# A change to a kernel

A Trainium2 kernel in Tile. Each change is traced through the code before it is run; then its result is given, and at the end why.

## The inputs

From the reference program:

~~~python
D_MODEL = 1024
BATCH = 1
SEQ = 2048
DEPTH = 1
MIX_WIDTH = D_MODEL
HG_WIDTH = MIX_WIDTH // 2
HG_HEAD_DIM = 128
HG_HEADS = HG_WIDTH // HG_HEAD_DIM
HG_EXPAND = 128
HG_FDIM = HG_HEADS * HG_EXPAND
HG_CHUNK = 64
ATT_WIDTH = MIX_WIDTH - HG_WIDTH
ATT_HEAD_DIM = 64
ATT_HEADS = ATT_WIDTH // ATT_HEAD_DIM
DILATED_PAIRS = ((128, 1), (512, 4), (2048, 16))
ATT_BLOCK = 128
D_FF = ((8 * D_MODEL + 3 * 256 - 1) // (3 * 256)) * 256
RMS_EPS = 1e-6
IN_SIZES = (HG_FDIM, HG_FDIM, HG_WIDTH, HG_WIDTH, ATT_WIDTH, ATT_WIDTH, ATT_WIDTH)
IN_WIDTH = HG_FDIM * 2 + HG_WIDTH * 2 + ATT_WIDTH * 3
kernel_name = 'hybrid_hgrn2_dilated_attn_adaln_block'
_first_inputs = setup_inputs
_narrow_inputs = setup_inputs
_drawn_inputs = setup_inputs
def setup_inputs(seed: int = 0) -> dict:
    key = jax.random.key(seed)
    ks = jax.random.split(key, 14)
    def nrm(k, shape, scale):
        return jax.random.normal(k, shape, jnp.float32) * scale
    return {
        'x': nrm(ks[0], (BATCH, SEQ, D_MODEL), 1.0),
        'c': nrm(ks[1], (BATCH, D_MODEL), 1.0),
        'w_ada': nrm(ks[2], (DEPTH, D_MODEL, 6 * D_MODEL), D_MODEL ** -0.5),
        'b_ada': nrm(ks[3], (DEPTH, 6 * D_MODEL), 0.01),
        'norm1_g': 1.0 + nrm(ks[4], (DEPTH, D_MODEL), 0.01),
        'w_in': nrm(ks[5], (DEPTH, D_MODEL, IN_WIDTH), D_MODEL ** -0.5),
        'hg_lb_logits': nrm(ks[6], (DEPTH + 1, HG_FDIM), 0.1),
        'hg_onorm_g': 1.0 + nrm(ks[7], (DEPTH, HG_HEAD_DIM), 0.01),
        'att_onorm_g': 1.0 + nrm(ks[8], (DEPTH, ATT_WIDTH), 0.01),
        'w_out': nrm(ks[9], (DEPTH, MIX_WIDTH, D_MODEL), MIX_WIDTH ** -0.5),
        'norm2_g': 1.0 + nrm(ks[10], (DEPTH, D_MODEL), 0.01),
        'w_gate_up': nrm(ks[11], (DEPTH, D_MODEL, 2 * D_FF), D_MODEL ** -0.5),
        'w_down': nrm(ks[12], (DEPTH, D_FF, D_MODEL), D_FF ** -0.5),
        'final_g': 1.0 + nrm(ks[13], (D_MODEL,), 0.01),
    }
def setup_inputs(seed=0):
    import zlib
    import numpy as np
    out = dict(_first_inputs(seed))
    spreads = {}
    factors = {'b_ada': 3.473,
     'norm1_g': 8.0,
     'hg_lb_logits': 8.0,
     'hg_onorm_g': 8.0,
     'att_onorm_g': 8.0,
     'norm2_g': 8.0,
     'final_g': 5.576}
    for name, (base, spread) in spreads.items():
        noise = np.random.default_rng([zlib.crc32(name.encode()), seed]).standard_normal(out[name].shape)
        drawn = base * np.exp(spread * noise) if base else spread * noise
        out[name] = jnp.asarray(drawn.astype(out[name].dtype))
    for name, factor in factors.items():
        out[name] = (out[name] * factor).astype(out[name].dtype)
    return out
def setup_inputs(seed=0):
    out = dict(_narrow_inputs(seed))
    wider = {'hg_onorm_g': 4.74, 'att_onorm_g': 12.0, 'norm2_g': 5.31, 'final_g': 6.38}
    for name, times in wider.items():
        mean = out[name].mean()
        out[name] = (mean + times * (out[name] - mean)).astype(out[name].dtype)
    return out
def setup_inputs(seed=0):
    import zlib
    import numpy as np
    out = dict(_drawn_inputs(seed))
    spreads = {}
    factors = {}
    for name, (base, spread) in spreads.items():
        noise = np.random.default_rng([zlib.crc32(name.encode()), seed]).standard_normal(out[name].shape)
        drawn = base * np.exp(spread * noise) if base else spread * noise
        out[name] = jnp.asarray(drawn.astype(out[name].dtype))
    for name, factor in factors.items():
        out[name] = (out[name] * factor).astype(out[name].dtype)
    return out
~~~

## The kernel

This version passes the check below. Parts that the changes do not touch are left out, as marked.

~~~python
import itertools
from contextlib import ExitStack, nullcontext
import numpy as np
import concourse.bass as bass
import concourse.tile as tile
from concourse import mybir
from concourse._compat import with_exitstack
F32 = mybir.dt.float32
F32R = mybir.dt.float32r
U32 = mybir.dt.uint32
BF16 = mybir.dt.bfloat16
AF = mybir.ActivationFunctionType
ALU = mybir.AluOpType
PSUM = bass.MemoryType.PSUM
DRAM = bass.MemoryType.DRAM
P = 128
S = 2048
D = 1024
KT = D // P
# ... lines 20 to 25 left out
CH = 512
NCH = S // CH
T = 344
BLK = [(0, 344), (344, 344), (688, 344), (1032, 344), (1376, 336), (1712, 336)]
# ... lines 30 to 35 left out
V_C, V_B, V_G1, V_G2, V_GF, V_L0, V_L1, V_ON, V_AG = 0, 8, 56, 64, 72, 80, 84, 88, 89
V_END = 93
@with_exitstack
def hybrid_block(ctx, tc, xT, small, cst, w_ada, w_ft, w_tk, w_out, w_gu, w_dn, out):
    nc = tc.nc
    act, dve, pool, pe = nc.scalar, nc.vector, nc.gpsimd, nc.tensor
    const = ctx.enter_context(tc.tile_pool(name="const", bufs=1))
    dram = ctx.enter_context(tc.tile_pool(name="dram", bufs=1, space=DRAM))
    act.preload_act_table_set("natural_log_exp_and_others")
    sm = const.tile([P, V_END], F32, name="sm")
    nc.sync.dma_start(out=sm, in_=small)
    mods = const.tile([P, 48], F32, name="mods")
    gs1 = const.tile([P, 8], F32, name="gs1")
    gs2 = const.tile([P, 8], F32, name="gs2")
    eps = const.tile([P, 1], F32, name="eps")
    pool.memset(eps, EPS)
    ones = const.tile([P, P], F32, name="ones")
    pool.memset(ones, 1.0)
    lb = const.tile([P, 4], F32, name="lb")
# ... lines 55 to 62 stand in the diff
        raw = wp.tile([P, 1024], F32, name="wraw", tag="wraw", bufs=raw_bufs)
        nc.sync.dma_start(out=raw, in_=src)
        hi = wp.tile([P, 1024], F32R, name="whi", tag="whi")
        lo = wp.tile([P, 1024], F32R, name="wlo", tag="wlo")
        act.copy(hi, raw)
        tt(lo_eng or pool, lo, raw, hi.bitcast(F32), ALU.subtract)
        return hi, lo
    def rstd_of(psum, dst, n):
        act.activation(dst, psum, AF.Ln, bias=eps, scale=1.0 / n)
        act.activation(dst, dst, AF.Exp, scale=-0.5)
    def ada_sums(pl, cact, gs, bufs, psum, chains=1):
        w = pl.tile([P, 2, 8, P], F32, name="adaw", tag="adaw", bufs=bufs)
        acc = [pl.tile([P, 2, P], F32, name="adaacc", tag="adaacc", bufs=2 * chains) for _ in range(chains)]
        for j, g in enumerate(gs):
            nc.sync.dma_start(out=w[:, j].rearrange("p k c -> p (k c)"), in_=w_ada[g])
        for k in range(8):
            a = acc[k % chains]
            if k < chains:
                dve.tensor_scalar(a, w[:, :, k, :], cact[:, k:k + 1], None, ALU.mult)
            else:
                dve.scalar_tensor_tensor(a, w[:, :, k, :], cact[:, k:k + 1], a, ALU.mult, ALU.add)
        ps = psum()
        for j, a in [(j, a) for j in range(2) for a in range(chains)]:
            pe.matmul(ps[:, j:j + 1], acc[a][:, j, :], ones[:, 0:1], start=j + a == 0, stop=j + a == chains,
                      skip_group_check=True)
        return ps
    def ada_pair(pl, pp, cact, g, bufs):
        ps = ada_sums(pl, cact, (g, g + 1), bufs, lambda: pp.tile([P, CH], F32, name="psM", tag="psM", bufs=1))
# ... lines 91 to 98 left out
    LAST = [15, 3, 0]
    def maxima_steps(qs, kh, mc, ca, psum, junk_tile):
        for lo in range(0, 48, 2):
            ps = psum().rearrange("p (z k) -> p z k", z=2)
            for z in range(2):
# ... lines 104 to 108 left out
                pe.matmul(o, by[br](qs)[:, r, qb], by[br](kh)[:, r, ks], start=z == 0, stop=z == 1,
                          skip_group_check=True)
# ... lines 111 to 125 left out
        mr, m, mh = tiles()
# ... lines 127 to 134 left out
    early = {}
    heads = {}
    def open_attention():
        cc = cq = cqx.enter_context(tc.tile_pool(name="cq", bufs=1, side="right", reuse_waits="tile"))
# ... lines 139 to 165 left out
    SLOTS = (0, 1, 2, 0, 1, 0, 1, 2)
    def prep(hd):
        cq, slot = early["cq"], SLOTS[hd]
# ... lines 169 to 173 left out
        pr, a = hd // 2, slice((hd % 2) * 64, (hd % 2) * 64 + 64)
        for dst, src in ((t["qs"][0:64], qk_d[pr][0]), (t["kh"][0:64], qk_d[4 + pr][0]),
                         (t["qs"][64:128], qk_d[pr][1]), (t["kh"][64:128], qk_d[4 + pr][0])):
            nc.sync.dma_start(out=dst.bitcast(F32), in_=src[a, :])
    def prep_x(hd, slot):
        pr, a = hd // 2, slice((hd % 2) * 64, (hd % 2) * 64 + 64)
        heads[hd]["qx"], heads[hd]["kl"] = slot
        for dst, src in ((slot[0][0:64], qk_d[pr][0]), (slot[1][0:64], qk_d[4 + pr][1])):
            nc.sync.dma_start(out=dst.bitcast(F32), in_=src[a, :])
    def prep_v(hd, br, slot):
        src = v_d[:, hd].rearrange("s z d -> s (z d)")
        dst = slot[:, :, 0:128].bitcast(F32)
        if br == 0:
            nc.sync.dma_start(out=dst, in_=src.rearrange("(j p) d -> p j d", p=P))
        elif br == 1:
            src = src.rearrange("(n p r) d -> p r n d", p=P, r=4)
            for r in range(4):
                nc.sync.dma_start(out=dst[:, 4 * r:4 * r + 4, :], in_=src[:, r])
        else:
            nc.sync.dma_start(out=dst, in_=src.rearrange("(p i) d -> p i d", i=16))
        heads[hd]["v"][br] = slot
    def maxima(hd, psum):
        t = heads[hd]
        yield from maxima_steps(t["qs"], t["kh"], t["mc"], early["consts"][0], psum,
                            lambda: early["cq"].tile([P, 256], F32, name="junk", tag="junk", bufs=2))
    def combine(hd, psum):
        cq = early["cq"]
        combine_max(hd, heads[hd]["mc"], early["consts"][1], psum, lambda: (
            cq.tile([16, 2, P], F32, name="mr", tag="mr", bufs=2), cq.tile([16, P], F32, name="mm", tag="mm", bufs=2),
            cq.tile([16, 2, P], F32R, name="mh", tag="mh", bufs=2)))
# ... lines 204 to 280 stand in the diff
        nc.scalar.dma_start(out=cs, in_=cst[:, 0:C_ATT])
        rst = cp.tile([P, 512], F32, name="rst")
        nc.scalar.dma_start(out=rst, in_=cst[:, C_RST:C_RST + 512])
        ident = cs[:, C_ID:C_ID + P]
        xp = ab.enter_context(tc.tile_pool(name="xp", bufs=1))
        wp = ab.enter_context(tc.tile_pool(name="wp", bufs=2))
        pp = ab.enter_context(tc.tile_pool(name="ppab", bufs=1, space=PSUM))
        cact = cp.tile([P, 8], F32, name="cact")
        c_in = sm[:, V_C:V_C + 8]
        dve.tensor_scalar(cact, c_in, -87.0, None, ALU.max)
        act.activation(cact, cact, AF.Exp, scale=-1.0)
        dve.tensor_scalar(cact, cact, 1.0, None, ALU.add)
        dve.reciprocal(cact, cact)
        tt(dve, cact, cact, c_in, ALU.mult)
        e0 = cp.tile([P, 4], F32, name="e0")
        e1 = cp.tile([P, 4], F32, name="e1")
        mx = cp.tile([P, 4], F32, name="mx")
        l0, l1 = sm[:, V_L0:V_L0 + 4], sm[:, V_L1:V_L1 + 4]
        tt(dve, mx, l0, l1, ALU.max)
        tt(dve, e0, l0, mx, ALU.subtract)
        tt(dve, e1, l1, mx, ALU.subtract)
# ... lines 302 to 307 left out
        hp = ab.enter_context(tc.tile_pool(name="hp", bufs=2))
# ... lines 309 to 315 left out
        def x_stats(c, xs=None):
            ssq = xp.tile([P, CH], F32, name="ssq", tag="ssq", bufs=1)
            for k in range(KT):
# ... lines 319 to 322 left out
                sq = xp.tile([P, CH], F32, name="sq", tag="sq", bufs=2)
# ... lines 324 to 327 left out
            rstd_x[c] = xp.tile([P, CH], F32, name="rstd", tag="rstd", bufs=2)
# ... lines 329 to 354 left out
        with tc.tile_pool(name="ada0", bufs=2) as pl:
# ... lines 356 to 387 left out
        hw = hwx.enter_context(tc.tile_pool(name="hw", bufs=2, side="right", reuse_waits="tile"))
# ... lines 389 to 451 left out
        def hg_project(half, hd, js=(0, 1, 2), xs=None):
# ... lines 453 to 461 left out
        def hg_mix(hd, c, x):
# ... lines 463 to 519 left out
            for n in range(4):
                ts = slice(n * P, (n + 1) * P)
                vn = v[:, n, hd * P:(hd + 1) * P]
                if states[hd] is not None:
                    pe.matmul(o_ps[:, ts], states[hd], q[:, ts], start=n == 0, stop=False, skip_group_check=True)
                pe.matmul(o_ps[:, ts], vn, sc[:, ts], start=n == 0 and states[hd] is None, stop=n == 3,
                          skip_group_check=True)
                if c == NCH - 1 and n == 3:
                    break
                u = pp.tile([P, CH], F32, name="psM", tag="psM", bufs=1)
# ... lines 530 to 532 left out
                    dve.tensor_copy(new, u[:, 0:P])
                else:
                    dve.scalar_tensor_tensor(new, states[hd], eb[:, n * P + 127:n * P + 128], u[:, 0:P],
                                             ALU.mult, ALU.add)
                states[hd] = new
            sq = T("hd", 2)
            act.activation(sq, o_ps, AF.Square)
            ss = pp.tile([P, CH], F32, name="psM", tag="psM", bufs=1)
            pe.matmul(ss, ones, sq, start=True, stop=True)
            rs = T("hd", 2)
            rstd_of(ss, rs, P)
# ... lines 544 to 550 stand in the diff
                token_major(0, 0, (0,))
                first = hg_project(0, 0, (0, 1))
                token_major(0, 0, (1,))
            else:
                token_major(half, 0)
            prev = None
            for hd in range(HG_HEADS):
                xs = hg_project(half, hd, (2,), first) if first and hd == 0 else hg_project(half, hd)
                if prev:
                    for c, x in prev[1].items():
                        hg_mix(prev[0], c, x)
                prev = hd, xs
            return prev
        def first_maxima():
            tags = itertools.cycle(("psL", "psO", "psM"))
            def psum():
                tag = next(tags)
                return pp.tile([P, CH], F32, name=tag, tag=tag, bufs=1)
            hwx.close()
            open_attention()
            for _ in maxima(0, psum):
                pass
            combine(0, psum)
        for half in range(2):
# ... lines 575 to 577 left out
            last = hg_half(half)
# ... lines 579 to 593 left out
    with ax:
        ap = ax.enter_context(tc.tile_pool(name="ap", bufs=1, reuse_waits="tile"))
# ... lines 596 to 598 left out
        for dst, src in zip((mt2, idb2), masks[0]):
# ... lines 600 to 603 left out
        pp = ax.enter_context(tc.tile_pool(name="ppat", bufs=1, space=PSUM, reuse_waits="tile"))
        ORDER, ORDER_7 = (0, 1, 2), (1, 2, 0)
        ATT, FIN, PRE, LAG, NEXT, START, STEPS, LOAD_V = 5, 2, 12, 4, 12, 2, 2, (15, 19, 23)
# ... lines 607 to 609 left out
        def at(delay, f):
            queue.setdefault(now[0] + delay, []).append(f)
        def put_v(hd, i):
            prep_v(hd, (ORDER_7 if hd == 7 else ORDER)[i], vslots[(3 * hd + i) % 4])
        def psS():
            return pp.tile([P, CH], F32, name="psS", tag="psS", bufs=3)
        def branch_steps(hd):
            t = heads[hd]
            mt, idb = masks[hd > 0]
            order = ORDER if hd < 7 else ORDER_7
# ... lines 620 to 627 left out
            def values(grp, ph, pl):
                br = grp[0][0]
                v = t["v"][br]
                for z, (br, r, n) in enumerate(grp):
# ... lines 632 to 634 left out
                    pieces = [(q0, 0, w)] if q0 % CH + w <= CH else [(q0, 0, P), (q0 + P, P, P)]
                    for g0, off, ww in pieces:
                        bk = g0 // CH
                        o = o_bank(bk)[:, g0 % CH:g0 % CH + ww]
                        end = bi % 4 == 3 and off == 0
                        for i, (cols_, mv) in enumerate((((64, 192), ph), ((0, 64), ph), ((64, 192), pl))):
                            pe.matmul(o[0:cols_[1] - cols_[0]], v[:, bi, cols_[0]:cols_[1]], mv[:, z, off:off + ww],
                                      start=not started[bk], stop=end and i == 2, skip_group_check=True)
                            started[bk] = True
                        if end:
                            evac.append((br, bk, o_ps.pop(bk)))
                            if br == order[0]:
                                drain()
            def drain():
                for br, bk, src in evac:
                    if br == 0:
                        dst = acc[:, bk * CH:(bk + 1) * CH]
                    elif br == 1:
                        dst = by[1](acc)[:, bk, :]
                    else:
                        dst = acc.rearrange("p (m r) -> p r m", r=16)[:, 4 * bk:4 * bk + 4, :]
                        src = src.rearrange("p (r m) -> p r m", r=4)
                    if br == order[0]:
                        act.copy(dst, src)
                    else:
                        tt(dve, dst, src, dst, ALU.add)
# ... lines 661 to 668 stand in the diff
                grp = blocks[lo:lo + 2]
                br = grp[0][0]
                ps = pp.tile([P, 2, 256], F32, name="psT", tag="psT", bufs=3)
                wid = 256 if br < 2 else P
                mixed_w = br < 2 and grp[1][2] == LAST[br]
                for z, (br, r, n) in enumerate(grp):
                    w = P if n == LAST[br] else 256
                    kb = slice(n * P, (n + 1) * P)
                    qv = slice(n * P, n * P + w)
                    o = ps[:, z, 0:w]
                    pe.matmul(o, by[br](t["kh"])[:, r, kb], by[br](t["qs"])[:, r, qv], start=z == 0, stop=False,
                              skip_group_check=True)
                    pe.matmul(o, by[br](t["kl"])[:, r, kb], by[br](t["qx"])[:, r, qv], start=False, stop=False,
                              skip_group_check=True)
                    if mixed_w:
                        pe.matmul(o, idb, mt[:, 0:w], start=False, stop=z == 1, skip_group_check=True)
                if not mixed_w:
                    pe.matmul(ps[:, :, 0:wid], idb, mt[:, 0:wid].unsqueeze(1).broadcast_to([P, 2, wid]),
                              start=False, stop=True, skip_group_check=True)
# ... lines 688 to 690 left out
                last = grp[1][2] == LAST[br]
                if br < 2 and not last:
                    parts = [(slice(0, 2), 256)]
                elif br < 2:
                    parts = [(slice(0, 1), 256), (slice(1, 2), P)]
                else:
                    parts = [(slice(0, 2), P)]
                for zs, w in parts:
                    act.activation(p[:, zs, 0:w], ps[:, zs, 0:w], AF.Exp)
                for zs, w in parts:
                    act.copy(ph[:, zs, 0:w], p[:, zs, 0:w])
                def low(parts=parts, p=p, ph=ph, pl=pl, eng=pool if lo // 2 in (POOL_LOW, POOL_LOW_7)[hd == 7] else dve):
                    for zs, w in parts:
                        tt(eng, pl[:, zs, 0:w], p[:, zs, 0:w], ph[:, zs, 0:w].bitcast(F32), ALU.subtract)
                at(1, low)
                at(LAG, lambda grp=grp, ph=ph, pl=pl: values(grp, ph, pl))
                at(LAG + 1, drain)
                yield
            if hd < 7:
                for c in range(NCH):
                    at(LAG + 1 + FIN * c, lambda c=c: finish_head(hd, c))
        def finish_head(hd, c):
            pr, a = hd // 2, (hd % 2) * 64
            acc = heads[hd]["acc"]
            rows = slice(a, a + 64)
            cc = slice(c * CH, (c + 1) * CH)
            rl = ap.tile([64, CH], F32, name="rl", tag="rl", bufs=4)
            act.activation(rl, acc[64:128, cc], AF.Ln)
# ... lines 719 to 725 stand in the diff
        prep(1)
        for hd in range(8):
            after = {} if hd else {1: [lambda: put_v(0, 1)], 2: [lambda: put_v(0, 2)]}
            if hd < 7:
                ms = maxima(hd + 1, psS)
                after[0] = [lambda: prep_x(hd + 1, qks[(hd + 1) % 2])]
                if hd and SLOTS[hd + 1] == SLOTS[hd - 1]:
                    after[0].insert(0, lambda: prep(hd + 1))
                if hd < 6 and SLOTS[hd + 2] != SLOTS[hd]:
                    after.setdefault(NEXT, []).append(lambda: prep(hd + 2))
                for i in range(24):
                    after.setdefault(START + int(i / STEPS), []).append(lambda: next(ms))
                after.setdefault(START + int(24 / STEPS), []).extend([lambda: combine(hd + 1, psS)])
# ... lines 739 to 756 stand in the diff
                for f in after.get(i, []):
                    f()
                for f in queue.pop(now[0], []):
                    f()
                now[0] += 1
# ... lines 762 to 837 stand in the diff
                res.append(a_tile(n))
                late.append(lambda: two_parts(dst, si))
                dst = res[-1]
            p11 = psG(n)
            product(p11, parts(b11), h["11"])
            act.copy(e[0], p11)
            with tc.issue_after(pace[0]) if pace else nullcontext():
                tt(dve, t1, b12, b11, ALU.subtract)
                tt(dve, t2, b22, t1, ALU.subtract)
            p5 = psG(n)
            product(p5, parts(t1), h["S1"])
            p6 = psG(n)
            product(p6, parts(t2), h["S2"])
            tt(dve, e[0], e[0], p6, ALU.add)
            tt(dve, b12, b22, b12, ALU.subtract)
            p7 = psG(n)
            product(p7, parts(b12), h["S3"])
            pace[:] = [tt(dve, e[1], e[0], p7, ALU.add).ins]
            tt(dve, e[2], e[1], p5, ALU.add)
            product(p11, parts(b21), h["12"], start=False)
            act.activation(e[3], p11, AF.Silu)
            tt(dve, b11, t2, b21, ALU.subtract)
            p4 = psG(n)
            product(p4, parts(b11), h["22"])
            tt(dve, e[1], e[1], p4, ALU.subtract)
            silu[:] = [act.activation(e[1], e[1], AF.Silu).ins]
            product(p5, parts(b22), h["S4"], start=False)
            tt(dve, e[0], e[0], p5, ALU.add)
            finish(e[3], e[0])
            finish(e[1], e[2])
            if not wait:
# ... lines 869 to 875 stand in the diff
                    wd[jh] = split(w_dn[g, jh])
                return wd[jh]
            order = [(j, i) for i in range(2) for j in range(8)] if then else \
                [(j, i) for j in range(8) for i in range(2)]
            for step, (j, i) in enumerate(order):
# ... lines 881 to 887 stand in the diff
                    ahi, alo = acts[z][i]
                    pe.matmul(ps, w[z][0][:, ws], ahi, start=z == 0, stop=False)
                    pe.matmul(ps, w[z][0][:, ws], alo, start=False, stop=False)
                    pe.matmul(ps, w[z][1][:, ws], ahi, start=False, stop=z == 1)
# ... lines 892 to 967 stand in the diff
    s, t = np.arange(P)[:, None], np.arange(P)[None, :]
    for lv in range(7):
        h = 1 << lv
        m = (s // (2 * h) == t // (2 * h)) & (s % (2 * h) < h) & (t % (2 * h) >= h)
        if lv == 0:
            m |= s == t
        c[:, C_MASK + lv * P:C_MASK + (lv + 1) * P] = m
    q, k = s, np.arange(256)[None, :]
    d = 128 + q - k
    c[:, C_ATT:C_ATT + 256] = np.where((d >= 0) & (d <= 128), 0.0, NEG)
# ... lines 978 to 981 left out
def cols(v):
    return np.asarray(v).reshape(-1, P).T
def ktiles(w, width):
    w = np.asarray(w)
    k, n = w.shape
    return w.reshape(k // P, P, n // width, width).transpose(2, 1, 0, 3).reshape(n // width, P, -1)
def kernel(**inputs):
# ... lines 989 to 1003 left out
        "w_out": ktiles(a["w_out"][0], P),
# ... lines 1005 to 1008 left out
    feed, args = {}, []
    for name, v in arrays.items():
        v = np.ascontiguousarray(v)
        feed[f"in_{name}"] = v
        args.append(nc.dram_tensor(f"in_{name}", v.shape, F32, kind="ExternalInput").ap())
    args.append(nc.dram_tensor("out_y", (P, 8, S), F32, kind="ExternalOutput").ap())
# ... lines 1015 to 1019 left out
~~~

## The check

Each version is built for the chip and then run in the instruction-level simulator with its race detector on. The run must end, and the outputs must be finite and agree with the reference within bounds. A version can fail by a data race, a semaphore race, a deadlock, NaN or inf, wrong values, a read of memory that it has not written, or a refusal by the build. The simulator fills memory that was never written with NaN and refuses most reads of bytes that still belong to an earlier tile. Tile gives a tile its slot at its first write; tiles of one tag take their slots in the order in which the code first writes them, while other ready work may be reordered; a deadlock over slots is found when the kernel is built. The race detector takes semaphore waits and drains, with what follows from them, as order. Queue order serves between TensorE's matmuls and transposes, except in the row-tile case below; on another engine it does not order a compute instruction's write after an earlier compute instruction's read, whatever the distance. It also counts as data races, when nothing orders them, two engines on one PSUM bank and 32-partition quadrant, reads included; two matmuls from different row tiles of one tiling mode into one bank and quadrant; and two Pool instructions in which different Q7 cores both read or both write the same 16 partitions, the cores being counted from each operand's start partition. A wait on an engine's compute instruction covers its earlier compute instructions. Most reads of SBUF or PSUM bytes last written under another tensor's name are refused, padding included.

## Change 1, to the kernel above

~~~diff
--- before.py
+++ after.py
@@ -55,8 +55,9 @@
     oml = const.tile([P, 4], F32, name="oml")
     qk_d = [[dram.tile([P, S], F32, name=f"qk_d{t}_{z}") for z in range(2)] for t in range(8)]
     v_d = dram.tile([S, 8, 2, 64], F32, name="v_d")
-    hg_d = [dram.tile([P, S], F32, name=f"hg_d{t}") for t in range(4)]
-    at_d = [dram.tile([P, S], F32, name=f"at_d{t}") for t in range(4)]
+    hg_d, at_d = [[[dram.tile([P, CH], F32, name=f"{nm}{t}_{c}") for c in range(NCH)] for t in range(4)]
+                  for nm in ("hg_d", "at_d")]
+    x2_d, h2_d = [[dram.tile([P, KT, CH], F32, name=f"{nm}{c}") for c in range(NCH)] for nm in ("x2_d", "h2_d")]
     def tt(eng, o, a, b, op):
         return eng.tensor_tensor(o, a, b, op)
     def split_w(wp, src, raw_bufs=2, lo_eng=None):
@@ -204,77 +205,62 @@
         for z in range(2):
             nc.sync.dma_start(out=heads[hd]["qx"][64 + 32 * z:65 + 32 * z, :].bitcast(F32),
                               in_=mn_d[hd][z:z + 1, :])
-    cx = ExitStack()
+    cx, wr = ExitStack(), ExitStack()
     cpool, silu = {}, []
-    def c_pool(name, **kw):
-        cpool[name] = cx.enter_context(tc.tile_pool(name=name, bufs=1, reuse_waits="tile", **kw))
+    def c_pool(name, stack=cx, **kw):
+        cpool[name] = stack.enter_context(tc.tile_pool(name=name, bufs=1, reuse_waits="tile", **kw))
         return cpool[name]
     def slot(m, n):
-        hp = cpool[{"11": "hp_1", "12": "hp_1", "S2": "hp_2", "S3": "hp_2"}.get(m, "hp_3")]
-        hi, lo = [hp.tile([P, 4, T], F32R, name=nm, tag=nm + m) for nm in ("chi", "clo")]
+        hi, lo = [cpool["hp"].tile([P, 4, T], F32R, name=nm, tag=nm + m) for nm in ("chi", "clo")]
         return [(hi[:, k, 0:n], lo[:, k, 0:n]) for k in range(4)]
+    def half_of(name):
+        t = cpool[name].tile([P, 2, 4, CH], F32R, name="mx", tag="mx")
+        return [(t[:, 0, k, :], t[:, 1, k, :]) for k in range(4)]
     def raw_w(src):
         raw = cpool["wp"].tile([P, 512], F32, name="wraw", tag="wraw", bufs=7)
         nc.sync.dma_start(out=raw, in_=src)
         return raw
-    def parts(raw, copy=act.copy):
+    def parts(raw, copy=act.copy, eng=pool):
         hi = cpool["wp"].tile([P, 512], F32R, name="whi", tag="whi", bufs=6)
         lo = cpool["wp"].tile([P, 512], F32R, name="wlo", tag="wlo", bufs=6)
         copy(hi, raw)
-        tt(pool, lo, raw, hi.bitcast(F32), ALU.subtract)
+        tt(eng, lo, raw, hi.bitcast(F32), ALU.subtract)
         return hi, lo
-    def split(src):
-        return [parts(raw_w(src[:, z * 512:(z + 1) * 512])) for z in range(2)]
-    def load_mix(src, n):
-        raw = cpool["wk_m"].tile([P, T], F32, name="mraw", tag="mraw", bufs=4)[:, 0:n]
+    def split(src, eng=pool):
+        return [parts(raw_w(src[:, z * 512:(z + 1) * 512]), eng=eng) for z in range(2)]
+    def load_mix(src):
+        raw = cpool["mr"].tile([P, CH], F32, name="mraw", tag="mraw", bufs=6)
         nc.sync.dma_start(out=raw, in_=src)
         return raw
     def two_parts(dst, src, eng=dve, copy=act.copy):
         hi, lo = dst
         copy(hi, src)
         tt(eng, lo, src, hi.bitcast(F32), ALU.subtract)
-    def mix_hg(b, h):
-        t0, n = BLK[b]
-        for k in range(4):
-            two_parts(h[k], load_mix(hg_d[k][:, t0:t0 + n], n))
-    def scratch(name, n, bufs=1):
-        return cpool["wk_m" if name in ("ssq", "sq", "rstd") else "wkc"].tile([P, T], F32, name=name, tag=name, bufs=bufs)[:, 0:n]
-    def rstds_from(ssqs, n, width, tag="rstd", load=False):
-        pss = []
-        for ssq in ssqs:
-            pss.append(cpool["pp_n"].tile([P, CH], F32, name="nps", tag="nps", bufs=1)[:, 0:n])
-            pe.matmul(pss[-1], ones, ssq, start=True, stop=True)
-        rstds = [scratch(tag, n, 2) for _ in ssqs]
-        if load:
-            with tc.issue_after(silu[0]):
-                tc.keep_in_program_order(act.preload_act_table_set("natural_log_exp_and_others"))
-        for rstd, ps in zip(rstds, pss):
-            i = act.activation(rstd, ps, AF.Ln, bias=eps, scale=1.0 / width)
-            if load:
-                tc.keep_in_program_order(i)
-        for rstd in rstds:
-            act.activation(rstd, rstd, AF.Exp, scale=-0.5)
-        return rstds
-    def add_square(box, src, n):
+    def norm_sum(ssq, n):
+        ps = cpool["pp_n"].tile([P, CH], F32, name="nps", tag="nps", bufs=1)[:, 0:n]
+        pe.matmul(ps, ones, ssq, start=True, stop=True)
+        return ps
+    def add_square(box, src, tile_of):
         if "ssq" not in box:
-            box["ssq"] = scratch("ssq", n, 2)
+            box["ssq"] = tile_of("ssq")
             act.activation(box["ssq"], src, AF.Square)
         else:
-            sq = scratch("sq", n, 2)
+            sq = tile_of("sq")
             act.activation(sq, src, AF.Square)
             tt(dve, box["ssq"], box["ssq"], sq, ALU.add)
-    def att_stats(b, load=False):
-        t0, n = BLK[b]
-        box, raws = {}, [load_mix(at_d[k][:, t0:t0 + n], n) for k in range(4)]
-        def squares():
-            for raw in raws:
-                add_square(box, raw, n)
-            return lambda: (raws, rstds_from([box["ssq"]], n, 512, load=load)[0])
-        return squares
-    def mix_att(h, raws, rstd):
+    def mix_tile(name):
+        return cpool["mr"].tile([P, CH], F32, name="a" + name, tag="a" + name, bufs=2 if name == "sq" else 1)
+    def att_squares(raws):
+        box = {}
+        for raw in raws:
+            add_square(box, raw, mix_tile)
+        return box["ssq"]
+    def att_half(dst, raws, ssq):
+        rstd = mix_tile("sq")
+        rstd_of(norm_sum(ssq, CH), rstd, 512)
         for k, raw in enumerate(raws):
             dve.scalar_tensor_tensor(raw, raw, sm[:, V_AG + k:V_AG + k + 1], rstd, ALU.mult, ALU.mult)
-            two_parts(h[k], raw)
+            two_parts(dst[k], raw)
     with ExitStack() as ab:
         cp = ab.enter_context(tc.tile_pool(name="cp", bufs=1))
         cs = cp.tile([P, C_ATT], F32, name="cs")
@@ -544,7 +530,7 @@
             y = T("hy", 2)
             dve.scalar_tensor_tensor(y, o_ps, sm[:, V_ON:V_ON + 1], rs, ALU.mult, ALU.mult)
             tt(dve, y, y, gs, ALU.mult)
-            nc.sync.dma_start(out=hg_d[hd][:, c * CH:(c + 1) * CH], in_=y)
+            nc.sync.dma_start(out=hg_d[hd][c], in_=y)
         def hg_half(half):
             first = None
             if half == 0:
@@ -661,8 +647,8 @@
                     if hd == 7 and br == 0:
                         finish_head(hd, bk)
                         if bk == 0:
-                            at(1, lambda: early.update(att=att_stats(0)))
-                            at(ATT, lambda: early.update(att=early["att"]()))
+                            at(1, lambda: early.update(raws=[load_mix(at_d[k][0]) for k in range(4)]))
+                            at(ATT, lambda: early.update(ssq=att_squares(early["raws"])))
                 evac.clear()
             blocks = sorted(BLOCKS, key=lambda b: order.index(b[0]))
             for lo in range(0, 48, 2):
@@ -719,7 +705,7 @@
             act.activation(rl, rl, AF.Exp, scale=-1.0)
             o = ap.tile([P, CH], F32, name="ao", tag="ao", bufs=4)
             tt(dve if hd == 7 else pool, o[rows, :], acc[0:64, cc], rl, ALU.mult)
-            (nc.scalar if hd == 7 else nc.sync).dma_start(out=at_d[pr][rows, cc], in_=o[rows, :])
+            (nc.scalar if hd == 7 else nc.sync).dma_start(out=at_d[pr][c][rows, :], in_=o[rows, :])
         for n in (3, 2, 1):
             vslots.insert(1, v_slot(ap, n))
         qks.append(qk_slot(ap, 1))
@@ -739,18 +725,19 @@
                 for br, i in enumerate(LOAD_V):
                     after.setdefault(i, []).append(lambda br=br: put_v(hd + 1, br))
             if hd == 7:
-                n = BLK[0][1]
-                mix, raws, ws = [], [], []
+                hgs, raws, ws = {}, [], []
+                FIRST = [(0, 0), (1, 0), (2, 0), (3, 0), (0, 1), (1, 1)]
                 def begin():
                     cqx.close()
-                    for nm in ("hp_1", "wp", "wk_m"):
-                        c_pool(nm, side="right")
-                    mix.extend(slot("11", n) + slot("12", n))
-                    raws.extend(load_mix(hg_d[k][:, 0:n], n) for k in range(4))
-                    raws.extend(raw_w(w_out[j][:, z * 512:(z + 1) * 512]) for j in range(3) for z in range(2))
+                    c_pool("wp", side="right")
+                    c_pool("mr", wr, side="right")
+                    c_pool("hg0", wr, side="right")
+                    hgs[0] = half_of("hg0")
+                    raws.extend(load_mix(hg_d[k][0]) for k in range(4))
+                    raws.extend(raw_w(w_out[j][:, z * 512:(z + 1) * 512]) for j, z in FIRST)
                 after[LAG + 2] = [begin]
                 for k in range(4):
-                    after.setdefault(PRE + k, []).append(lambda k=k: two_parts(mix[k], raws[k], copy=dve.tensor_copy))
+                    after.setdefault(PRE + k, []).append(lambda k=k: two_parts(hgs[0][k], raws[k], copy=dve.tensor_copy))
                 for k in range(6):
                     after.setdefault(PRE + 4 + k, []).append(lambda k=k: ws.append(parts(raws[4 + k], dve.tensor_copy)))
             for i, _ in enumerate(branch_steps(hd)):
@@ -762,76 +749,162 @@
         for i in sorted(queue):
             for f in queue[i]:
                 f()
+    ga1, sh2, ga2 = mods[:, 16:24], mods[:, 24:32], mods[:, 40:48]
+    def product(ps, w, h, start=True, stop=True):
+        for k, (hi, lo) in enumerate(h):
+            ws = slice(k * P, (k + 1) * P)
+            pe.matmul(ps, w[0][:, ws], hi, start=start and k == 0, stop=False, skip_group_check=True)
+            pe.matmul(ps, w[0][:, ws], lo, start=False, stop=False, skip_group_check=True)
+            last = pe.matmul(ps, w[1][:, ws], hi, start=False, stop=stop and k == 3, skip_group_check=True)
+        return last.ins
+    def psG(n):
+        return cpool["ppc"].tile([P, CH], F32, name="psG", tag="psG", bufs=4)[:, 0:n]
+    def load_block(dst, src_d, b):
+        t0, n = BLK[b]
+        for c in range(t0 // CH, (t0 + n - 1) // CH + 1):
+            lo, hi = max(t0, c * CH), min(t0 + n, (c + 1) * CH)
+            nc.sync.dma_start(out=dst[:, :, lo - t0:hi - t0], in_=src_d[c][:, :, lo - c * CH:hi - c * CH])
+        return dst[:, :, 0:n]
+    def operand_pieces(h, blocks, n, temp):
+        t = {}
+        for i, b in enumerate(blocks):
+            for k in range(KT):
+                t[i + 1, k // 4 + 1, k % 4] = b[:, k, :]
+        def piece(m, k):
+            if k == 0:
+                h[m] = slot(m, n)
+            t11, t12, t21, t22 = [t[i, j, k] for i in (1, 2) for j in (1, 2)]
+            if m == "11":
+                v = t11
+            elif m == "S1":
+                v = temp(n)
+                tt(dve, v, t21, t22, ALU.add)
+            elif m == "S3":
+                v = t21
+                tt(dve, v, t11, t21, ALU.subtract)
+            elif m == "S2":
+                v = t11
+                tt(dve, v, t22, t21, ALU.subtract)
+            elif m == "12":
+                v = t12
+            elif m == "22":
+                v = t22
+            else:
+                v = t12
+                tt(dve, v, t12, t11, ALU.subtract)
+            two_parts(h[m][k], v, pool if m in ("22", "S4") else dve)
+        return [lambda m=m, k=k: piece(m, k) for m in ("11", "S1", "S3", "S2", "12", "22", "S4") for k in range(4)]
+    h = {}
+    with ExitStack() as wl:
+        for nm in ("hg1", "at0", "xw0", "xw1", "at1", "wsc"):
+            c_pool(nm, wl)
+        for nm in ("pp_d", "ppc", "pp_n"):
+            c_pool(nm, space=PSUM)
+        def w_tile(name, bufs=2):
+            return cpool["wsc"].tile([P, CH], F32, name=name, tag=name, bufs=bufs)
+        def load_xw(c):
+            x = cpool[f"xw{c % 2}"].tile([P, KT, CH], F32, name="xw", tag="xw")
+            for k in range(KT):
+                nc.sync.dma_start(out=x[:, k, :], in_=xT[:, k, c * CH:(c + 1) * CH])
+            return x
+        def norm_out(c, x, ssq):
+            rstd = w_tile("rstd", 1)
+            rstd_of(norm_sum(ssq, CH), rstd, D)
+            for k in range(KT):
+                v = w_tile("hv")
+                tt(dve, v, x[:, k, :], rstd, ALU.mult)
+                act.activation(v, v, AF.Identity, scale=gs2[:, k:k + 1], bias=sh2[:, k:k + 1])
+                nc.scalar.dma_start(out=h2_d[c][:, k, :], in_=v)
+        wq = {(0, j): [None, None] for j in range(4)}
+        for (j, z), w in zip(FIRST, ws):
+            wq[0, j][z] = w
+        order = [(c, j) for c in range(NCH) for j in range(KT)]
+        def weights(i):
+            for c, j in order[i:i + 3]:
+                w = wq.setdefault((c, j), [None, None])
+                for z in range(2):
+                    if not w[z]:
+                        w[z] = parts(raw_w(w_out[j][:, z * 512:(z + 1) * 512]), eng=dve)
+            return wq[order[i]]
+        xs, ats, boxes = {0: load_xw(0)}, {}, {}
+        begun = []
+        for j in range(4):
+            begun.append(psG(CH))
+            product(begun[-1], wq[0, j][0], hgs[0], True, False)
+        ats[0] = half_of("at0")
+        att_half(ats[0], early["raws"], early["ssq"])
+        pieces = []
+        for i, (c, j) in enumerate(order):
+            if j == 0:
+                box = boxes[c] = {}
+                if c + 1 < NCH:
+                    raws = [load_mix(hg_d[k][c + 1]) for k in range(4)]
+            w = weights(i)
+            if begun:
+                ps = begun.pop(0)
+            else:
+                ps = psG(CH)
+                product(ps, w[0], hgs[c], True, False)
+            end = product(ps, w[1], ats[c], False, True)
+            x = xs[c][:, j, :]
+            dve.scalar_tensor_tensor(x, ps, ga1[:, j:j + 1], x, ALU.mult, ALU.add)
+            add_square(box, x, w_tile)
+            nc.scalar.dma_start(out=x2_d[c][:, j, :], in_=x)
+            if c + 1 < NCH:
+                if j == 0:
+                    hgs[c + 1] = half_of(f"hg{(c + 1) % 2}")
+                if j < 2:
+                    for k in (2 * j, 2 * j + 1):
+                        two_parts(hgs[c + 1][k], raws[k])
+                if j == 2:
+                    raws = [load_mix(at_d[k][c + 1]) for k in range(4)]
+                if j == 3:
+                    ssq = att_squares(raws)
+            if c and j == 1:
+                with tc.issue_after(end):
+                    norm_out(c - 1, xs[c - 1], boxes[c - 1]["ssq"])
+            if c + 1 < NCH:
+                if j == 3:
+                    xs[c + 1] = load_xw(c + 1)
+                if j == 4:
+                    ats[c + 1] = half_of(f"at{(c + 1) % 2}")
+                    with tc.issue_after(end):
+                        att_half(ats[c + 1], raws, ssq)
+            if c == NCH - 1:
+                if j == 0:
+                    wr.close()
+                    c_pool("hp", side="right")
+                if j == 1:
+                    n = BLK[0][1]
+                    tiles = [cpool[nm].tile([P, KT, CH], F32R if nm == "at0" else F32, name="hr", tag=tag)
+                             for nm, tag in (("at0", "mx"), ("xw0", "xw"))]
+                    tiles[0] = tiles[0].bitcast(F32)
+                    pieces = operand_pieces(h, [load_block(t, h2_d, b) for b, t in enumerate(tiles)], n,
+                                            lambda n: w_tile("hs")[:, 0:n])
+                else:
+                    for _ in range(min(5, len(pieces))):
+                        pieces.pop(0)()
+        norm_out(NCH - 1, xs[NCH - 1], box["ssq"])
+        while pieces:
+            pieces.pop(0)()
     with cx:
-        for nm in ("hp_2", "hp_3"):
-            c_pool(nm, side="right")
-        xp1, xp0, wk, wk_a = [c_pool(nm) for nm in ("xpc1", "xpc0", "wkc", "wk_a")]
-        pp_d, pp, pp_n = [c_pool(nm, space=PSUM) for nm in ("pp_d", "ppc", "pp_n")]
-        ga1, sh2, ga2 = mods[:, 16:24], mods[:, 24:32], mods[:, 40:48]
+        for nm in ("wk_h", "wk_a", "wkc", "xpc0", "xpc1"):
+            c_pool(nm)
+        pp_d, wk_a = cpool["pp_d"], cpool["wk_a"]
+        def hm(n):
+            return cpool["wk_h"].tile([P, T], F32, name="hm", tag="hm", bufs=6)[:, 0:n]
         def a_tile(n):
             return tuple(wk_a.tile([P, T], F32R, name=nm, tag=nm, bufs=8)[:, 0:n] for nm in ("ahi", "alo"))
-        def product(ps, w, h, start=True, stop=True):
-            for k, (hi, lo) in enumerate(h):
-                ws = slice(k * P, (k + 1) * P)
-                pe.matmul(ps, w[0][:, ws], hi, start=start and k == 0, stop=False, skip_group_check=True)
-                pe.matmul(ps, w[0][:, ws], lo, start=False, stop=False, skip_group_check=True)
-                pe.matmul(ps, w[1][:, ws], hi, start=False, stop=stop and k == 3, skip_group_check=True)
-        def psG(n):
-            return pp.tile([P, CH], F32, name="psG", tag="psG", bufs=4)[:, 0:n]
-        def load_x(b):
-            t0, n = BLK[b]
-            xt = (xp0, xp1)[b // 2 % 2].tile([P, 8, T], F32, name="xc", tag=f"xc{b % 2}")
-            nc.sync.dma_start(out=xt[:, :, 0:n], in_=xT[:, :, t0:t0 + n])
-            return xt
-        def w_out_block(b, mix, xt, ws=(), begun=()):
-            n, box = BLK[b][1], {}
-            for j in range(8):
-                w = ws[j] if j < len(ws) else split(w_out[j])
-                ps = begun[j] if j < len(begun) else psG(n)
-                for z in range(j < len(begun), 2):
-                    product(ps, w[z], mix[4 * z:4 * z + 4], z == 0, z == 1)
-                x = xt[:, j, 0:n]
-                dve.scalar_tensor_tensor(x, ps, ga1[:, j:j + 1], x, ALU.mult, ALU.add)
-                add_square(box, x, n)
-            return rstds_from([box["ssq"]], n, D, "rstd2")[0]
-        def modulated(x, rstd, k, n):
-            v = wk_a.tile([P, T], F32, name="hm", tag="hm", bufs=6)[:, 0:n]
-            tt(dve, v, x[:, k, 0:n], rstd, ALU.mult)
-            act.activation(v, v, AF.Identity, scale=gs2[:, k:k + 1], bias=sh2[:, k:k + 1])
-            return v
+        def x_tiles(p):
+            return [cpool[f"xpc{p % 2}"].tile([P, KT, T], F32, name="xc", tag=f"xc{i}") for i in range(2)]
+        def load_blocks(p, src_d):
+            return [load_block(t, src_d, 2 * p + i) for i, t in enumerate(x_tiles(p))]
         pace = []
-        def operands_first(h, x, rstd, n):
-            for z, m in enumerate(("11", "12")):
-                h[m] = slot(m, n)
-                for k in range(4):
-                    two_parts(h[m][k], modulated(x, rstd, k + 4 * z, n))
-        def operands(h, x, rstd, n):
-            for m in ("S1", "S2", "S3", "22", "S4"):
-                h[m] = slot(m, n)
-            def whole(m, k):
-                v = wk_a.tile([P, T], F32, name="hm", tag="hm", bufs=6)[:, 0:n]
-                hi, lo = h[m][k]
-                tt(dve, v, hi.bitcast(F32), lo.bitcast(F32), ALU.add)
-                return v
-            for k in range(4):
-                t21, t22 = modulated(x, rstd, k, n), modulated(x, rstd, k + 4, n)
-                t11 = whole("11", k)
-                s = wk_a.tile([P, T], F32, name="hm", tag="hm", bufs=6)[:, 0:n]
-                tt(dve, s, t21, t22, ALU.add)
-                two_parts(h["S1"][k], s)
-                tt(dve, s, s, t11, ALU.subtract)
-                two_parts(h["S2"][k], s)
-                tt(dve, t21, t11, t21, ALU.subtract)
-                two_parts(h["S3"][k], t21, pool)
-                two_parts(h["22"][k], t22, pool)
-                t12 = whole("12", k)
-                tt(dve, s, t12, s, ALU.subtract)
-                two_parts(h["S4"][k], s, pool)
         def gate_up(f, h, n, wait=False):
             b11, b12 = raw_w(w_gu[f][:, 0:512]), raw_w(w_gu[FT + f][:, 0:512])
             b22, b21 = raw_w(w_gu[FT + f][:, 512:1024]), raw_w(w_gu[f][:, 512:1024])
-            t1, t2 = [wk_a.tile([P, 512], F32, name="wt", tag="wt", bufs=2) for _ in range(2)]
-            e = [wk_a.tile([P, T], F32, name="hm", tag="hm", bufs=6)[:, 0:n] for i in range(4)]
+            t1, t2 = [cpool["wk_h"].tile([P, 512], F32, name="wt", tag="wt", bufs=2) for _ in range(2)]
+            e = [hm(n) for _ in range(4)]
             res, late = [], []
             def finish(si, u):
                 tt(dve, si, si, u, ALU.mult)
@@ -869,7 +942,7 @@
                 for f in late:
                     f()
             return res, late
-        def down(g, acts, xs, n, p, then=None, soon=()):
+        def down(g, acts, xs, n, then=None, soon=(), extra=(), every=1):
             wd = {}
             def weights(jh):
                 if jh not in wd:
@@ -881,7 +954,7 @@
                 if step == 4:
                     for f in soon:
                         f()
-                w, x = weights(j // 4), xs[i][:, j, 0:n]
+                w, x = weights(j // 4), xs[i][:, j, :]
                 ws = slice(j % 4 * P, (j % 4 + 1) * P)
                 ps = pp_d.tile([P, CH], F32, name="psD", tag="psD", bufs=3)[:, 0:n]
                 for z in range(2):
@@ -892,76 +965,71 @@
                 dve.scalar_tensor_tensor(x, ps, ga2[:, j:j + 1], x, ALU.mult, ALU.add)
                 if then:
                     then(i, j)
-        def final_scale(b, xt, rstd):
+                if extra and step % every == every - 1:
+                    extra.pop(0)()
+        def f_tile(n):
+            return lambda name: cpool["wkc"].tile([P, T], F32, name=name, tag=name, bufs=2)[:, 0:n]
+        def final_stats(box, x, j, n):
+            add_square(box, x[:, j, :], f_tile(n))
+            act.activation(x[:, j, :], x[:, j, :], AF.Copy, scale=sm[:, V_GF + j:V_GF + j + 1])
+        def final_rstd(box, n, load):
+            ps = norm_sum(box["ssq"], n)
+            rstd = f_tile(n)("rstd")
+            if load:
+                with tc.issue_after(silu[0]):
+                    tc.keep_in_program_order(act.preload_act_table_set("natural_log_exp_and_others"))
+                tc.keep_in_program_order(act.activation(rstd, ps, AF.Ln, bias=eps, scale=1.0 / D))
+            else:
+                act.activation(rstd, ps, AF.Ln, bias=eps, scale=1.0 / D)
+            act.activation(rstd, rstd, AF.Exp, scale=-0.5)
+            box["rstd"] = rstd
+        def final_scale(b, x, k, rstd):
             t0, n = BLK[b]
-            for k in range(KT):
-                x = xt[:, k, 0:n]
-                tt(pool if b == 4 or k % 3 == 2 else dve, x, x, rstd, ALU.mult)
-                nc.sync.dma_start(out=out[:, k, t0:t0 + n], in_=x)
-        def final_stats(box, x, j, n):
-            add_square(box, x[:, j, 0:n], n)
-            act.activation(x[:, j, 0:n], x[:, j, 0:n], AF.Copy, scale=sm[:, V_GF + j:V_GF + j + 1])
-        def finish(g, acts, xs, n, p):
+            tt(pool if b == 4 or k % 3 == 2 else dve, x[:, k, :], x[:, k, :], rstd, ALU.mult)
+            nc.sync.dma_start(out=out[:, k, t0:t0 + n], in_=x[:, k, :])
+        def finish_steps(p, xs, n):
             boxes = {}, {}
-            for j in range(8):
-                for box, x in zip(boxes, xs):
-                    final_stats(box, x, j, n)
-            for i, rstd in enumerate(rstds_from([box["ssq"] for box in boxes], n, D, load=True)):
-                final_scale(2 * p + i, xs[i], rstd)
-        def mixed(b, mix, *begun):
-            x = load_x(b)
-            return x, w_out_block(b, mix, x, *begun)
-        def mix_of(b, mix, load=False):
-            mix_hg(b, mix[:4])
-            mix_att(mix[4:], *att_stats(b, load=load)()())
-            return mix
-        n = BLK[0][1]
-        ws, begun = [ws[2 * j:2 * j + 2] for j in range(3)], []
-        for w in ws:
-            begun.append(psG(n))
-            product(begun[-1], w[0], mix[:4], True, False)
-        mix_att(mix[4:], *early["att"]())
-        mix1 = mix_of(1, slot("S2", n) + slot("S3", n))
-        x0, rstd0 = mixed(0, mix, ws, begun)
-        left = []
+            steps = [lambda i=i, j=j: final_stats(boxes[i], xs[i], j, n) for i in range(2) for j in range(KT)]
+            steps.insert(11, lambda: final_rstd(boxes[0], n, True))
+            steps += [lambda k=k: final_scale(2 * p, xs[0], k, boxes[0]["rstd"]) for k in range(KT)]
+            steps.insert(20, lambda: final_rstd(boxes[1], n, True))
+            steps += [lambda k=k: final_scale(2 * p + 1, xs[1], k, boxes[1]["rstd"]) for k in range(KT)]
+            return steps
+        last = None
         for p in range(3):
-            n, h = BLK[2 * p][1], {}
-            operands_first(h, x0, rstd0, n)
-            x1, rstd1 = mixed(2 * p + 1, mix1)
-            xs = [x0, x1]
-            if p < 2:
-                nn = BLK[2 * p + 2][1]
-                x0, rstd0 = mixed(2 * p + 2, mix_of(2 * p + 2, [a_tile(nn) for _ in range(8)]))
-            else:
-                finish_args = left[-1]
-                for args in left:
-                    down(*args)
-                left = []
-            operands(h, x1, rstd1, n)
+            n = BLK[2 * p][1]
+            xs = load_blocks(p, x2_d)
+            steps = finish_steps(p - 1, *last) if p else []
             for g in range(11):
                 acts = [gate_up(2 * g, h, n)[0]]
-                if g == 1 and p == 2:
-                    finish(*finish_args)
                 a, late = gate_up(2 * g + 1, h, n, True)
                 acts.append(a)
-                if g == 10 and p < 2:
-                    mix1 = mix_of(2 * p + 3, slot("S2", nn) + slot("S3", nn), True)
-                if g and not (g == 10 and p == 1):
-                    down(*left.pop(), soon=late)
-                else:
+                if g == 0:
                     for f in late:
                         f()
-                left.append((g, acts, xs, n, p))
-            if p == 0:
-                finish_args = left.pop()
-                down(*finish_args)
-                finish(*finish_args)
+                elif g < 10:
+                    down(g - 1, left, xs, n, soon=late, extra=steps, every=2)
+                left = acts if g < 10 else left
+                if g == 6 and p < 2:
+                    raw = load_blocks(p + 1, h2_d)
+            pieces = []
+            if p < 2:
+                h = {}
+                pieces = operand_pieces(h, raw, BLK[2 * p + 2][1], hm)
+            down(9, left, xs, n, soon=late, extra=pieces)
+            if p < 2:
+                down(10, acts, xs, n, extra=pieces)
+                while pieces:
+                    pieces.pop(0)()
+            last = xs, n
         boxes = {}, {}
         def then(i, j):
             final_stats(boxes[i], xs[i], j, n)
             if j == 7:
-                final_scale(4 + i, xs[i], rstds_from([boxes[i]["ssq"]], n, D, load=i == 0)[0])
-        down(*left.pop(), then)
+                final_rstd(boxes[i], n, i == 0)
+                for k in range(KT):
+                    final_scale(4 + i, xs[i], k, boxes[i]["rstd"])
+        down(10, acts, xs, n, then)
 def constants():
     c = np.zeros((P, C_END), np.float32)
     c[:, C_ID:C_ID + P] = np.eye(P)
~~~

### Trace

1. Hunks in order.
 - DRAM: `hg_d`, `at_d` split into [P, 512] tiles per chunk; new `x2_d`, `h2_d`, each [P, 8, 512] per chunk.
 - Helpers: `c_pool` gains `stack`; seven operand pairs move into one pool `hp`; `half_of` makes a [P, 2, 4, 512] tile, tag `mx`; `mraw` becomes [P, 512] with 6 buffers in `mr`; `norm_sum`, `att_squares`, `att_half` replace the old norm code.
 - Head outputs: `hg_d[hd][c]`, `at_d[pr][c][rows, :]`.
 - Head 7: `begin` opens `wp`, `mr`, `hg0` on the right; `FIRST` names six weight halves.
 - New w_out loop over four chunks: pools `hg1`, `at0`, `xw0`, `xw1`, `at1`, `wsc` in `wl`; PSUM pools `pp_d`, `ppc`, `pp_n`; near its end `wr.close()` and `c_pool("hp", side="right")`.
 - Gate/down: pools `wk_h`, `wk_a`, `wkc`, `xpc0`, `xpc1`; `down` gains `extra`; final norm becomes steps.

2. PSUM: `psD` 3, `psG` 4, `nps` 1, at one 2 KiB bank each, give 8 banks. The four `begun` tiles take all four `psG`; at i = 4 the fifth tile needs the first, which was read by the `scalar_tensor_tensor` at i = 0. It closes.

3. Do the six `whi` slots deadlock? The six prepared halves are (0,z0), (1,z0), (2,z0), (3,z0), (0,z1), (1,z1). All four z0 products are emitted before `weights(0)`. Then `weights(0)` makes (2,z1) in slot 0, whose reader is past. `weights(1)` makes (3,z1) in slot 1. `weights(2)` makes both halves of j = 4 in slots 2 and 3, also read. `weights(3)` takes slots 4 and 5, last read at i = 0 and 1. `weights(4)` takes slots 0 and 1, last read at i = 2 and 3. The window stays exactly six wide, with each release already emitted.

4. `mraw`, six slots: four hg loads are consumed at steps `PRE + k`. The four at loads follow after bank 0 of the last branch. They are last read in `att_half(ats[0], ...)`, emitted before the loop. The four loads for chunk 1 come next, are consumed at j = 0 and 1, and the at loads follow at j = 2. No reader sits behind a blocked writer. `asq` has two slots, of which `rstd` takes one after the squares; no ring forms.

5. Chunk buffers: `hgs[2]` goes into `hg0` at c = 1, j = 0, while `hgs[0]` was last read at c = 0, j = 7. `ats[2]` goes into `at0` at c = 1, j = 4, after `ats[0]` at c = 0, j = 7. `xs[2]` goes into `xw0` at c = 1, j = 3, after `norm_out(0, ...)` at c = 1, j = 1. At c = 3, j = 1, `norm_out(2)` precedes the new `xw0` tile, and `ats[2]` is done. All accesses are under Tile's tags, so its waits cover them.

6. Data for `load_block`: block 0 reads chunk 0 columns 0–343. Block 1 (344–687) splits into chunk 0 columns 344–511 at destination 0–167 and chunk 1 columns 0–175 at 168–343. `norm_out(0)` and `norm_out(1)` wrote these already. Block 5 is 1712–2047, all in chunk 3, written by the last `norm_out`. The `at0` reuse has the same 16384 bytes, and its DMA writes the tile through the F32 view.

7. Operand formulas in order: S1 = t21 + t22; S3 = t11 − t21, put into t21; S2 = t22 − S3 = t22 − t11 + t21, put into t11, equal to the old S1 − t11. S4 = t12 − S2, the same as the old one. "11" is copied before t11 is overwritten, "12" and "22" before or without change. The values agree.

8. Right-side stack: `wp`, `mr`, `hg0`. `wr.close()` pops `hg0` then `mr`, and `hp` lands beside `wp`. At c = 3 the operands are `hgs[3]` in `hg1` and `ats[3]` in `at1`, so the closed pools have no later reader. But do all open pools fit from this point? `wl` closes only after the last `pieces` have run.

9. Bytes per partition with `hp` open inside `wl`:
 - `hp`: 7 operands × 2 tags × 4 × 344 × 4 = 14 × 5504 = 77056.
 - `wp`: (7 + 6 + 6) × 2048 = 38912.
 - `hg1`, `at0`, `at1`: 2 × 4 × 512 × 4 = 16384 each, 49152.
 - `xw0`, `xw1`: 8 × 512 × 4 = 16384 each, 32768.
 - `wsc`: `ssq` 2, `sq` 2, `rstd` 1, `hv` 2, `hs` 2, so 9 × 2048 = 18432.
 Sum: 77056 + 38912 + 49152 + 32768 + 18432 = 216320.
 `const`, padded to 32 bytes: sm 384, mods 192, gs1 32, gs2 32, eps 32, ones 512, lb 32, oml 32 = 1248. Total 217568.

10. Limit: the Trainium skill's SBUF page gives 224 KiB active less 16 KiB of DMA descriptor scratch, about 208 KiB, or 212992 bytes. The excess is 4576 bytes. Is the limit perhaps looser? The old version's pools in the w_out and gate/down part: hp_1/2/3 77056, `wp` 38912, `wk_m` 5504 + 8256 = 13760, two `xpc` 44032, `wkc` 2752, `wk_a` 22016 + 8256 + 4096 = 34368, const 1248, total 212128. That leaves 864 bytes under 212992, consistent with the limit and no proof against it.

11. Could some of `hp` fall outside `wl`? `pieces` has 28 entries; j = 2..7 pop five each, 30 chances, and `while pieces` follows, all inside `with ExitStack() as wl`. All seven `slot(m, n)` tags are made there. Every `wsc` tag is also used inside `wl`. None of the six left pools is closed earlier, so the overlap is real.

12. Before `hp`: `wp` 38912 + `mr` (6 + 1 + 2) × 2048 = 18432 + `hg0` 16384 + left 100352 + 1248 = 175328, which fits. After `wl`: `hp` and `wp` 115968, `wk_h` 12352, `wk_a` 22016, `wkc` 8256, `xpc` 44032, const 1248 = 203872, which fits. Only the overlap near the end of the w_out loop exceeds the space.

13. Final steps: 16 + 1 + 8 + 1 + 8 = 34, popped 8 per `down` from g = 1, done by g = 5, before `load_blocks(p + 1, h2_d)` at g = 6 reuses the same `xpc` pool. The order there holds.

14. Weighing: the logic, slots and values trace clean. The pool total while `hp` and the `wl` pools coexist exceeds the usable partition by 4576 bytes on every schedule, and allocation is met before any run. The forecast is a refusal by the build for lack of SBUF space; the remaining doubt is the exact usable size.

Verdict before the run: the build refuses it (chance of passing: 15 in 100).

### Result

The version was refused by the build.

~~~text
ValueError: Not enough space for pool "hp" with 75.25 kb per partition, max_allocated=0 in MemoryType.SB. There was 70.625 kb per partition left
  Pool allocated at kernel.py:211
  line 1084, in kernel: hybrid_block(tc, *args)
~~~

## Trying a fix

Steps 9 and 10 found this: `hp`, 77056 bytes, is the message's 75.25 kb, against 70.625 kb left beside the `wl` pools, so 4736 bytes are missing. Trimming short-lived `wsc` scratch supplies them: `hs` shares the two `hv` slots, and `sq` keeps one.

~~~diff
--- before.py
+++ after.py
@@ -802,5 +802,5 @@
             c_pool(nm, space=PSUM)
         def w_tile(name, bufs=2):
-            return cpool["wsc"].tile([P, CH], F32, name=name, tag=name, bufs=bufs)
+            return cpool["wsc"].tile([P, CH], F32, name=name, tag=name, bufs=1 if name == "sq" else bufs)
         def load_xw(c):
             x = cpool[f"xw{c % 2}"].tile([P, KT, CH], F32, name="xw", tag="xw")
@@ -881,5 +881,5 @@
                     tiles[0] = tiles[0].bitcast(F32)
                     pieces = operand_pieces(h, [load_block(t, h2_d, b) for b, t in enumerate(tiles)], n,
-                                            lambda n: w_tile("hs")[:, 0:n])
+                                            lambda n: w_tile("hv")[:, 0:n])
                 else:
                     for _ in range(min(5, len(pieces))):
~~~

`wsc` falls from nine slots to six, freeing 6144 bytes where 4736 were missing; 1408 remain. Each `sq` is read by the add emitted right after its square. The operand sums fall between `norm_out(2)` and the last `norm_out`, and each is consumed inside its own piece, so no slot cycle forms. The remaining risk is a second fault behind the refused allocation, in the new reuse of tiles or in the loads across chunks. Chance of passing: 76 in 100.

The patched version passed the check.

The run confirms that the three buffers removed from `wsc` make room for `hp`, with the order of the loops unchanged; neither edit was tested alone, and the patched version was not run on a chip. The patch cures the fault for the check. It gives up the second `sq` buffer, so a square must wait for the previous add, and separate slots for `hs`. Narrowing `hs` to `T` columns instead would free 1344 bytes, too few alone.

## Why change 1 failed

The rule comes from the message: a pool is placed only if its whole size fits in what the open pools leave. Before the change, the operand pools `hp_1`, `hp_2` and `hp_3` never stood beside the whole-chunk tiles of `wl`. Beside the operand pools, `wp` and `const`, the old kernel held 94912 bytes by step 10's count, where the pools of `wl` take 100352, and its total fitted. The change lets `hp` open while all of `wl` is still held.

On a chip. The build refuses this version, so no program exists and nothing reaches a chip.

The trace in hindsight. The forecast of a refusal was right. Steps 8, 9 and 11 decided it: `hp` opens inside `wl`, the pools were summed in bytes, and no part of `hp` falls outside the overlap.

The excess of 4576 bytes in steps 10 and 14 is false; the shortage is 4736. It rests on step 10's approximate limit of 212992. The message implies 212832 for `hp` and the printed pools, and nothing printed explains the difference of 160.

Step 10's total of 212128 for the old kernel recounts: its `wkc` does hold two `rstd2` tiles, 2752 bytes. The spare there is 704 against the implied space, not 864. Step 14's doubt over the exact usable size stays open: the 160 bytes may be a smaller limit or something held in left-out lines, and either way the space left is short. The sums of 217568, 175328 and 203872 recount as well.

The refusal tested none of the closures in steps 2 to 7 and 13. The patched version passed with those lines unchanged, apart from the scratch tiles, and no second fault showed.

To carry over. When a change opens a large pool before the previous phase's pools close, add up every pool open at that moment in bytes, counting each tag times its buffers. If a buffer is then dropped to make room, check that the old tile's last reader is emitted before the next first write.
